# Page-transpose schedule of the decode attention: K pages turned in pairs on even steps, with the matching bank waits and Vector-engine evictions moved

A Trainium2 kernel in raw Bass, reviewed for correctness before it was run.

## The reference

~~~python
import math
import jax
import jax.numpy as jnp
from jax import lax
import numpy as np
D_MODEL = 1024
BATCH = 1
SEQ = 512
DEPTH = 1
DEC_BATCH = 8
DEC_SEQ = 4
PAST_LEN = 2048
PAGE_SIZE = 128
N_HEADS = 8
HEAD_DIM = 64
D_ATTN = N_HEADS * HEAD_DIM
MOBA_BLOCK = 256
MOBA_TOPK = 3
Q_BLOCK = 128
N_GROUPS = 8
D_SGU = 512
GROUP_DIM = D_SGU // N_GROUPS
CHUNK = 128
N_BUCKETS = 32
MAX_DISTANCE = 128
EPS = 1e-6
LN_EPS = 1e-5
SPLIT_POINTS = (D_ATTN, 2 * D_ATTN, 3 * D_ATTN, 4 * D_ATTN, 4 * D_ATTN + D_SGU, 4 * D_ATTN + 2 * D_SGU, 4 * D_ATTN + 3 * D_SGU, 4 * D_ATTN + 3 * D_SGU + D_MODEL)
D_IN_PROJ = 4 * D_ATTN + 3 * D_SGU + 2 * D_MODEL
kernel_name = 'hybrid_moba_gmlp_decode_step'
def rmsnorm(x, g):
    xf = x.astype(jnp.float32)
    y = xf * lax.rsqrt(jnp.mean(xf * xf, axis=-1, keepdims=True) + EPS)
    return (y * g.astype(jnp.float32)).astype(x.dtype)
def layernorm(x, g, b):
    xf = x.astype(jnp.float32)
    mu = jnp.mean(xf, axis=-1, keepdims=True)
    var = jnp.mean(jnp.square(xf - mu), axis=-1, keepdims=True)
    y = (xf - mu) * lax.rsqrt(var + LN_EPS)
    return (y * g.astype(jnp.float32) + b.astype(jnp.float32)).astype(x.dtype)
def rel_bucket(dist):
    max_exact = N_BUCKETS // 2
    d = jnp.maximum(dist, 0)
    df = jnp.maximum(d, 1).astype(jnp.float32)
    log_b = max_exact + (jnp.log(df / max_exact) / math.log(MAX_DISTANCE / max_exact) * (N_BUCKETS - max_exact)).astype(jnp.int32)
    return jnp.where(d < max_exact, d, jnp.minimum(log_b, N_BUCKETS - 1))
def mixer_inputs(x, norm_g, w_in, ln_g, ln_b):
    b, s = x.shape[0], x.shape[1]
    h = rmsnorm(x, norm_g)
    proj = jnp.einsum('bsd,de->bse', h, w_in)
    q, k, v, g_a, u, v_s, g_b, m_a, m_b = jnp.split(proj, SPLIT_POINTS, axis=-1)
    q = q.reshape(b, s, N_HEADS, HEAD_DIM)
    k = k.reshape(b, s, N_HEADS, HEAD_DIM)
    v = v.reshape(b, s, N_HEADS, HEAD_DIM)
    u = jax.nn.gelu(u)
    v_s = layernorm(jax.nn.gelu(v_s), ln_g, ln_b)
    return q, k, v, g_a, u, v_s, g_b, m_a, m_b
def merge_branches(x, attn, sgu, g_a, g_b, m_a, m_b, w_pa, w_pb, w_o):
    b, s = x.shape[0], x.shape[1]
    y_a = attn.reshape(b, s, D_ATTN) * jax.nn.silu(g_a)
    y_b = sgu * jax.nn.silu(g_b)
    mixed = jax.nn.sigmoid(m_a) * jnp.einsum('bse,ed->bsd', y_a, w_pa) + jax.nn.sigmoid(m_b) * jnp.einsum('bse,ed->bsd', y_b, w_pb)
    return x + jnp.einsum('bsd,de->bse', mixed, w_o)
def moba_prompt(q, k, v, rel_table):
    b, s = q.shape[0], q.shape[1]
    n_blk = -(-s // MOBA_BLOCK)
    n_qb = s // Q_BLOCK
    pad = n_blk * MOBA_BLOCK - s
    kb = jnp.pad(k, ((0, 0), (0, pad), (0, 0), (0, 0))).reshape(b, n_blk, MOBA_BLOCK, N_HEADS, HEAD_DIM).transpose(0, 3, 1, 2, 4)
    vb = jnp.pad(v, ((0, 0), (0, pad), (0, 0), (0, 0))).reshape(b, n_blk, MOBA_BLOCK, N_HEADS, HEAD_DIM).transpose(0, 3, 1, 2, 4)
    k_mean = jnp.mean(kb.astype(jnp.float32), axis=3)
    q_pos = jnp.arange(s)
    q_blk = q_pos // MOBA_BLOCK
    gate = jnp.einsum('bshd,bhnd->bhsn', q.astype(jnp.float32), k_mean)
    gate = jnp.where(jnp.arange(n_blk)[None, :] < q_blk[:, None], gate, -jnp.inf)
    n_sel = min(MOBA_TOPK, n_blk)
    _, sel = lax.top_k(gate, n_sel)
    valid = sel < q_blk[None, None, :, None]
    def to_items(a):
        return a.reshape(b, N_HEADS, n_qb, Q_BLOCK, n_sel).transpose(0, 2, 1, 3, 4).reshape(b * n_qb, N_HEADS, Q_BLOCK, n_sel)
    q_items = q.reshape(b * n_qb, Q_BLOCK, N_HEADS, HEAD_DIM)
    b_idx = jnp.repeat(jnp.arange(b), n_qb)
    qb_idx = jnp.tile(jnp.arange(n_qb), b)
    table_t = rel_table.T.astype(jnp.float32)
    offs = jnp.arange(MOBA_BLOCK)
    h_ar = jnp.arange(N_HEADS)[:, None, None]
    scale = HEAD_DIM ** -0.5
    n_k_sel = n_sel * MOBA_BLOCK
    def step(args):
        q_i, sel_i, valid_i, bi, qbi = args
        kb_i = kb[bi]
        vb_i = vb[bi]
        pos_i = qbi * Q_BLOCK + jnp.arange(Q_BLOCK)
        own = (qbi * Q_BLOCK) // MOBA_BLOCK
        k_sel = kb_i[h_ar, sel_i].astype(jnp.float32)
        v_sel = vb_i[h_ar, sel_i].astype(jnp.float32)
        k_own = lax.dynamic_index_in_dim(kb_i, own, axis=1, keepdims=False).astype(jnp.float32)
        v_own = lax.dynamic_index_in_dim(vb_i, own, axis=1, keepdims=False).astype(jnp.float32)
        qf = q_i.astype(jnp.float32) * scale
        sel_pos = sel_i[..., None] * MOBA_BLOCK + offs
        own_pos = own * MOBA_BLOCK + offs
        s_sel = jnp.einsum('qhd,hqnkd->hqnk', qf, k_sel) + table_t[h_ar[..., None], rel_bucket(pos_i[None, :, None, None] - sel_pos)]
        s_sel = jnp.where(valid_i[..., None], s_sel, -jnp.inf).reshape(N_HEADS, Q_BLOCK, n_k_sel)
        s_own = jnp.einsum('qhd,hkd->hqk', qf, k_own) + table_t[:, rel_bucket(pos_i[:, None] - own_pos[None, :])]
        s_own = jnp.where(own_pos[None, None, :] <= pos_i[None, :, None], s_own, -jnp.inf)
        p = jax.nn.softmax(jnp.concatenate([s_sel, s_own], axis=-1), axis=-1)
        out = jnp.einsum('hqk,hqkd->qhd', p[..., :n_k_sel], v_sel.reshape(N_HEADS, Q_BLOCK, n_k_sel, HEAD_DIM)) + jnp.einsum('hqk,hkd->qhd', p[..., n_k_sel:], v_own)
        return out.astype(q.dtype)
    out = lax.map(step, (q_items, to_items(sel), to_items(valid), b_idx, qb_idx))
    return out.reshape(b, s, N_HEADS, HEAD_DIM)
def moba_sample(q, k, v, cache_k, cache_v, layer, page_table, rel_table):
    db, t = q.shape[0], q.shape[1]
    n_pages = page_table.shape[1]
    past = n_pages * PAGE_SIZE
    ppb = MOBA_BLOCK // PAGE_SIZE
    own = past // MOBA_BLOCK
    n_full = own
    r = past - own * MOBA_BLOCK
    q_pos = past + jnp.arange(t)
    table_t = rel_table.T.astype(jnp.float32)
    scale = HEAD_DIM ** -0.5
    qf = q.astype(jnp.float32) * scale
    offs = jnp.arange(MOBA_BLOCK)
    logit_parts = []
    k_loc, v_loc = k, v
    if r > 0:
        own_pages = page_table[:, own * ppb:]
        k_loc = jnp.concatenate([cache_k[layer, own_pages].reshape(db, r, N_HEADS, HEAD_DIM).astype(k.dtype), k], axis=1)
        v_loc = jnp.concatenate([cache_v[layer, own_pages].reshape(db, r, N_HEADS, HEAD_DIM).astype(v.dtype), v], axis=1)
    loc_pos = own * MOBA_BLOCK + jnp.arange(r + t)
    s_loc = jnp.einsum('bthd,bkhd->bhtk', qf, k_loc.astype(jnp.float32)) + table_t[:, rel_bucket(q_pos[:, None] - loc_pos[None, :])][None]
    s_loc = jnp.where(loc_pos[None, None, None, :] <= q_pos[None, None, :, None], s_loc, -jnp.inf)
    if n_full > 0:
        k_full = cache_k[layer, page_table[:, :n_full * ppb]]
        k_mean = jnp.mean(k_full.astype(jnp.float32).reshape(db, n_full, ppb * PAGE_SIZE, N_HEADS, HEAD_DIM), axis=2)
        gate = jnp.einsum('bthd,bnhd->bhtn', q.astype(jnp.float32), k_mean)
        n_sel = min(MOBA_TOPK, n_full)
        _, sel = lax.top_k(gate, n_sel)
        page_idx = sel[..., None] * ppb + jnp.arange(ppb)
        phys = page_table[jnp.arange(db)[:, None, None, None, None], page_idx]
        h6 = jnp.arange(N_HEADS)[None, :, None, None, None, None]
        rows = jnp.arange(PAGE_SIZE)
        n_k_sel = n_sel * MOBA_BLOCK
        k_sel = cache_k[layer, phys[..., None], rows, h6].reshape(db, N_HEADS, t, n_k_sel, HEAD_DIM).astype(jnp.float32)
        v_sel = cache_v[layer, phys[..., None], rows, h6].reshape(db, N_HEADS, t, n_k_sel, HEAD_DIM).astype(jnp.float32)
        sel_pos = (sel[..., None] * MOBA_BLOCK + offs).reshape(db, N_HEADS, t, n_k_sel)
        h4 = jnp.arange(N_HEADS)[None, :, None, None]
        s_sel = jnp.einsum('bthd,bhtkd->bhtk', qf, k_sel) + table_t[h4, rel_bucket(q_pos[None, None, :, None] - sel_pos)]
        p = jax.nn.softmax(jnp.concatenate([s_sel, s_loc], axis=-1), axis=-1)
        out = jnp.einsum('bhtk,bhtkd->bthd', p[..., :n_k_sel], v_sel) + jnp.einsum('bhtk,bkhd->bthd', p[..., n_k_sel:], v_loc.astype(jnp.float32))
    else:
        p = jax.nn.softmax(s_loc, axis=-1)
        out = jnp.einsum('bhtk,bkhd->bthd', p, v_loc.astype(jnp.float32))
    return out.astype(q.dtype)
def sgu_prompt(u, v_n, w_s, b_s):
    b, s = u.shape[0], u.shape[1]
    nc = s // CHUNK
    vg = v_n.reshape(b, nc, CHUNK, N_GROUPS, GROUP_DIM)
    w = jnp.tril(w_s)
    z = jnp.einsum('gts,bcsgd->bctgd', w, vg) + b_s.T[None, None, :, :, None]
    return u * z.reshape(b, s, D_SGU)
def sgu_sample(u, v_n, w_s, b_s):
    b, t = u.shape[0], u.shape[1]
    vg = v_n.reshape(b, t, N_GROUPS, GROUP_DIM)
    w = jnp.tril(w_s[:, :t, :t])
    z = jnp.einsum('gts,bsgd->btgd', w, vg) + b_s[:, :t].T[None, :, :, None]
    return u * z.reshape(b, t, D_SGU)
def setup_inputs(seed: int = 0) -> dict:
    key = jax.random.key(seed)
    ks = jax.random.split(key, 18)
    n_pages = PAST_LEN // PAGE_SIZE
    n_used = DEC_BATCH * n_pages
    n_phys = (5 * n_used) // 4
    nrm = jax.random.normal
    f32 = jnp.float32
    x_prompt = nrm(ks[0], (BATCH, SEQ, D_MODEL), f32)
    x_sample = nrm(ks[1], (DEC_BATCH, DEC_SEQ, D_MODEL), f32)
    cache_k = nrm(ks[2], (DEPTH, n_phys, PAGE_SIZE, N_HEADS, HEAD_DIM), f32)
    cache_v = nrm(ks[3], (DEPTH, n_phys, PAGE_SIZE, N_HEADS, HEAD_DIM), f32)
    page_table = jax.random.permutation(ks[4], n_phys)[:n_used].reshape(DEC_BATCH, n_pages).astype(jnp.int32)
    rel_bias = 0.5 * nrm(ks[5], (N_BUCKETS, N_HEADS), f32)
    norm_g = 1.0 + 0.1 * nrm(ks[6], (DEPTH, D_MODEL), f32)
    w_in = nrm(ks[7], (DEPTH, D_MODEL, D_IN_PROJ), f32) * D_MODEL ** -0.5
    sgu_ln_g = 1.0 + 0.1 * nrm(ks[8], (DEPTH, D_SGU), f32)
    sgu_ln_b = 0.02 * nrm(ks[9], (DEPTH, D_SGU), f32)
    w_s = nrm(ks[10], (DEPTH, N_GROUPS, CHUNK, CHUNK), f32) * CHUNK ** -0.5
    b_s = 1.0 + 0.1 * nrm(ks[11], (DEPTH, N_GROUPS, CHUNK), f32)
    w_pa = nrm(ks[12], (DEPTH, D_ATTN, D_MODEL), f32) * D_ATTN ** -0.5
    w_pb = nrm(ks[13], (DEPTH, D_SGU, D_MODEL), f32) * D_SGU ** -0.5
    w_o = nrm(ks[14], (DEPTH, D_MODEL, D_MODEL), f32) * D_MODEL ** -0.5
    final_norm_g = 1.0 + 0.1 * nrm(ks[15], (D_MODEL,), f32)
    return {'x_prompt': x_prompt, 'x_sample': x_sample, 'cache_k': cache_k, 'cache_v': cache_v,
            'page_table': page_table, 'rel_bias': rel_bias, 'norm_g': norm_g, 'w_in': w_in,
            'sgu_ln_g': sgu_ln_g, 'sgu_ln_b': sgu_ln_b, 'w_s': w_s, 'b_s': b_s,
            'w_pa': w_pa, 'w_pb': w_pb, 'w_o': w_o, 'final_norm_g': final_norm_g}
def reference(x_prompt, x_sample, cache_k, cache_v, page_table, rel_bias, norm_g, w_in, sgu_ln_g, sgu_ln_b, w_s, b_s, w_pa, w_pb, w_o, final_norm_g):
    xp, xs = x_prompt, x_sample
    k_p_rows, v_p_rows, k_s_rows, v_s_rows, sgu_rows = [], [], [], [], []
    for l in range(DEPTH):
        q, k, v, g_a, u, v_n, g_b, m_a, m_b = mixer_inputs(xp, norm_g[l], w_in[l], sgu_ln_g[l], sgu_ln_b[l])
        attn = moba_prompt(q, k, v, rel_bias)
        sgu = sgu_prompt(u, v_n, w_s[l], b_s[l])
        xp = merge_branches(xp, attn, sgu, g_a, g_b, m_a, m_b, w_pa[l], w_pb[l], w_o[l])
        k_p_rows.append(k)
        v_p_rows.append(v)
        q, k, v, g_a, u, v_n, g_b, m_a, m_b = mixer_inputs(xs, norm_g[l], w_in[l], sgu_ln_g[l], sgu_ln_b[l])
        attn = moba_sample(q, k, v, cache_k, cache_v, l, page_table, rel_bias)
        sgu = sgu_sample(u, v_n, w_s[l], b_s[l])
        xs = merge_branches(xs, attn, sgu, g_a, g_b, m_a, m_b, w_pa[l], w_pb[l], w_o[l])
        k_s_rows.append(k)
        v_s_rows.append(v)
        sgu_rows.append(v_n)
    y_prompt = rmsnorm(xp, final_norm_g)
    y_sample = rmsnorm(xs, final_norm_g)
    k_prompt_new = jnp.stack(k_p_rows)
    v_prompt_new = jnp.stack(v_p_rows)
    k_sample_new = jnp.stack(k_s_rows)
    v_sample_new = jnp.stack(v_s_rows)
    sgu_v_sample_new = jnp.stack(sgu_rows)
    return (y_prompt, y_sample, k_prompt_new, v_prompt_new, k_sample_new, v_sample_new, sgu_v_sample_new)
_drawn_inputs = setup_inputs
def setup_inputs(seed=0):
    import zlib
    import numpy as np
    out = dict(_drawn_inputs(seed))
    spreads = {}
    factors = {'cache_k': 3.185, 'cache_v': 2.94, 'sgu_ln_b': 2.893, 'b_s': 2.74}
    for name, (base, spread) in spreads.items():
        noise = np.random.default_rng([zlib.crc32(name.encode()), seed]).standard_normal(out[name].shape)
        drawn = base * np.exp(spread * noise) if base else spread * noise
        out[name] = jnp.asarray(drawn.astype(out[name].dtype))
    for name, factor in factors.items():
        out[name] = (out[name] * factor).astype(out[name].dtype)
    return out
~~~

## The kernel before

This version passed the check below.

Parts that the change does not touch are left out, as marked.

~~~python
import math
from contextlib import ExitStack
import numpy as np
import concourse.bass as bass
from concourse import mybir
F32 = mybir.dt.float32
F32R = mybir.dt.float32r
I32 = mybir.dt.int32
ALU = mybir.AluOpType
ACT = mybir.ActivationFunctionType
AX = mybir.AxisListType
P = 128
DM = 1024
SEQ = 512
NB = 8
TD = 4
NSR = NB * TD
ROWS = SEQ + NSR
HALF = ROWS // 2
KC = DM // P
NH = 8
HD = 64
DA = NH * HD
PAIRS = DA // P
PAST = 2048
PG = 128
NPG = PAST // PG
PAGES = NB * NPG
TOPK = 3
NBUCK = 32
MAXD = 128
EPS = 1e-6
LN_EPS = 1e-5
UNIT = 8.0
NEG = -1e30
GELU_C = math.sqrt(2.0 / math.pi)
GELU_S = math.sqrt(0.044715)
VLEN = 384
KR = 5
VR_ = 4
KB = 6
N_QKV = 12
T_GA, T_GMA, T_GV, T_GU, T_GB, T_GMB, T_PB, T_PA, T_WO = 12, 16, 24, 28, 32, 36, 44, 48, 52
COLUMN = (list(range(0, 12)) + list(range(12, 16)) + list(range(28, 36)) + list(range(20, 24))
          + list(range(16, 20)) + list(range(24, 28)) + list(range(36, 44)))
N_TILES = 60
GA, GB, GMA, GU, GV, GMB = 0, 4, 8, 16, 20, 16
LAG = 20
CLOSE = {28: 132, 29: 133, 30: 134, 31: 137}
EXTRA = 116
STEPS = 144
def bucket(d):
# ... lines 53 to 55 left out
    half = NBUCK // 2
    return min(half + int(math.log(d / half) / math.log(MAXD / half) * (NBUCK - half)), NBUCK - 1)
def onehot(dists):
    e = np.zeros((NBUCK, len(dists)), np.float32)
# ... lines 60 to 63 left out
C_ID, C_SUM, C_OWN, C_PAIR, C_TRI, C_FLIP = 0, 128, 256, 260, 262, 326
C_KEPT = 326
C_COLS = 454
I_E15, I_ELOC, I_EVEC, I_VMASK, I_LOCM = 0, 512, 640, 1024, 1408
I_COLS = 1664
T_TRIL, T_REP, T_DIAG = 0, 128, 160
T_COLS = 192
# ... lines 71 to 95 left out
def matmuls_before(n):
    if n <= T_PB:
        return 2 * n
    return 2 * T_PB + 4 * min(n - T_PB, 8) + 2 * max(n - T_WO, 0)
def evictions_before(n):
    return min(n, T_PB) + max(n - T_WO, 0)
def values_step(q):
    return CLOSE.get(q, 4 * q + LAG)
# ... lines 104 to 107 left out
def build(nc, x_p, x_s, cache_k, cache_v, page_table, rel_bias, norm_g, w_in, ln_g, ln_b, w_s, b_s, w_pa, w_pb,
          w_o, fin_g, cst, ini, sgc, y_p, y_s, k_p, v_p, k_s, v_s, sgu_s):
    with ExitStack() as ctx:
# ... lines 111 to 118 left out
        def sem(name):
            return ctx.enter_context(nc.semaphore(name))
        x_at = top[0]
        XH = sb("XH", [P, KC, ROWS], F32R)
        XL = sb("XL", [P, KC, ROWS], F32R)
        WRAW = sb("WRAW", [P, 2, KC, 2 * P])
        WH = sb("WH", [P, 2, KC, P], F32R)
        WL = sb("WL", [P, 2, KC, P], F32R)
        kv_at = top[0]
        KRAW = sb("KRAW", [P, KR, DA])
        KT = sb("KT", [P, KB, PAIRS, P])
        v_at = top[0]
        VRAW = sb("VRAW", [P, VR_, DA])
        qk_at = top[0]
        QT = sb("QT", [P, PAIRS, ROWS])
        KTS = sb("KTS", [P, PAIRS, ROWS])
        VROW = sb("VROW", [P, 4, DA])
        TPH = sb("TPH", [P, NH, 2 * P])
        APX = sb("APX", [P, 2, SEQ])
        APT = sb("APT", [P, 2, SEQ])
        g_at = top[0]
        G = sb("G", [P, 24, ROWS])
        TG = sb("TG", [P, 2, ROWS])
        CST = sb("CST", [P, C_KEPT])
        PTB = sb("PTB", [1, PAGES], I32)
        QC = sb("QC", [P, NB, PAIRS, 32])
        LOCS = sb("LOCS", [32, NB, 32])
        B15 = at("B15", [P, P], F32, top[0] - 4 * NB * 32)[96:128, :]
        VS = sb("VS", [P, DA])
        SC = sb("SC", [P, 4 * P])
        PT = sb("PT", [P, 4, P])
        SCL = sb("SCL", [32, 32])
        PLT = sb("PLT", [P, 32])
        OTS = sb("OTS", [P, P])
        ATS = sb("ATS", [P, PAIRS, NSR])
        KP = sb("KP", [P, 2, 4])
        R = sb("R", [P, 24])
        GS = sb("GS", [P, 24])
        CM1 = sb("CM1", [P, 8, 8])
        CM2 = sb("CM2", [P, 8, 8])
        RANK = sb("RANK", [P, 8])
        SEL = sb("SEL", [P, 8])
        BMX = sb("BMX", [P, 16])
        M1 = sb("M1", [P, 1])
        NEGM = sb("NEGM", [P, 1])
        OWN = sb("OWN", [P, 4, 2])
        OWS = sb("OWS", [P, 4])
        EB = sb("EB", [P, 4])
        L2 = sb("L2", [P, 5])
        LT = sb("LT", [P, 1])
        RL = sb("RL", [P, 1])
        LMX0 = sb("LMX0", [P, NB])
        LMX = sb("LMX", [P, NB])
        SS = sb("SS", [P, 8])
        MS = sb("MS", [P, 8])
        RSTD = sb("RSTD", [P, 8])
        NHALF = sb("NHALF", [P, 1])
        NMX = sb("NMX", [P, 2])
        PLS = sb("PLS", [P, 2])
        assert top[0] <= nc.sbuf_usable_end, (top[0], nc.sbuf_usable_end)
        o = g_at
        XR = at("XR", [P, 5, DM], F32, o); o += 5 * DM * 4
        GBC = at("GBC", [P, DM], F32, o); o += DM * 4
        JUNK = at("JUNK", [P, DM], F32, o); o += DM * 4
        INI = at("INI", [NBUCK, I_COLS], F32, o); o += I_COLS * 4
        TAB = at("TAB", [NBUCK, NH], F32, o); o += NH * 4
        TB = at("TB", [NBUCK, TD, P], F32, o); o += TD * P * 4
        VEC = at("VEC", [NH, VLEN], F32, o); o += VLEN * 4
        TREV = at("TREV", [P, NH, 2 * P], F32, o); o += NH * 2 * P * 4
        FLIP = at("FLIP", [P, P], F32, o); o += P * 4
        assert o <= g_at + 24 * ROWS * 4
        RS = at("RS", [P, 4, 4, P], F32, g_at + GB * ROWS * 4)
        VT = at("VT", [P, 2, ROWS], F32, g_at + GMA * ROWS * 4)
        RSS = at("RSS", [NSR, 4, P], F32, g_at + (GMA + 2) * ROWS * 4)
        o = qk_at
        YBH = at("YBH", [P, PAIRS, ROWS], F32R, o); o += PAIRS * ROWS * 4
        YBL = at("YBL", [P, PAIRS, ROWS], F32R, o); o += PAIRS * ROWS * 4
        mh_at = o
        VEX = at("VEX", [P, 8, DA], F32, o)
        VN = at("VN", [P, 4, DA], F32, o); o += 4 * DA * 4
        VNS = at("VNS", [NSR, DA], F32, o); o += DA * 4
        WSR = at("WSR", [P, NH, P], F32, o); o += NH * P * 4
        TZ = at("TZ", [P, 2, PAIRS, P], F32, o - NH * P * 4)
        WST = at("WST", [P, NH, P], F32, o); o += NH * P * 4
        WSB = at("WSB", [NSR, NH, NSR], F32, o); o += NH * NSR * 4
        LNG = at("LNG", [P, DA], F32, mh_at - PAIRS * ROWS * 4)
        LNB = at("LNB", [P, DA], F32, mh_at - PAIRS * ROWS * 4 + DA * 4)
        BSB = at("BSB", [P, PAIRS, P], F32, o)
        SGC = at("SGC", [P, T_COLS], F32, o); o += PAIRS * P * 4
        BST = at("BST", [P, 2, 8], F32, o); o += 64
        assert o <= g_at, (o, g_at)
        MH = at("MH", [P, KC, ROWS], F32R, mh_at)
        ML = at("ML", [P, KC, ROWS], F32R, kv_at)
        assert kv_at + 4 * KC * ROWS <= v_at
        FX = [at(f"FX{r}", [P, DM], F32, (x_at + 8704 + 4096 * r) if r < 2 else (x_at + 17408 + 8704 + 4096 * (r - 2)) if r < 4 else v_at)
              for r in range(5)]
        FG = at("FG", [P, DM], F32, v_at + 4096)
        FJ = at("FJ", [P, DM], F32, g_at + GB * ROWS * 4)
        FT = 16
        BK = [ctx.enter_context(nc.psum_tensor(f"BK{i}", [P, 512], F32)) for i in range(8)]
        SCB, OUT = BK[4], BK[5]
        MB = [BK[0], BK[1], BK[6], BK[7]]
        IDN = CST[:, C_ID:C_ID + P]
        SUM = CST[:, C_SUM:C_SUM + P]
        TRI = CST[:, C_TRI:C_TRI + 64].rearrange("p (n m) -> p n m", n=8)
        vec_d = nc.dram_tensor("vec_scratch", [NH, VLEN], F32, kind="Internal").ap()
# ... lines 225 to 237 left out
        loc_pe, loc_ok, lmx_pe, lmx_ok = sem("loc_pe"), sem("loc_ok"), sem("lmx_pe"), sem("lmx_ok")
        kt_pe, kt_act, kt_dve, sc_pe = sem("kt_pe"), sem("kt_act"), sem("kt_dve"), sem("sc_pe")
        r_ok, gm_pe, gm_ev, eb_ok, ex_ok = sem("r_ok"), sem("gm_pe"), sem("gm_ev"), sem("eb_ok"), sem("ex_ok")
        pt_pe, pt_ev, lm_pe, lm_ev = sem("pt_pe"), sem("pt_ev"), sem("lm_pe"), sem("lm_ev")
# ... lines 242 to 267 left out
        def _(sp):
# ... lines 269 to 324 left out
            for t in range(STEPS):
                if t + KR < PAGES:
                    load_k(t + KR)
                if t % 8 == 2:
# ... lines 329 to 338 left out
                if t == 133:
                    for i in range(EXTRA + 8, PAGES):
                        load_v(i)
                if t == 134:
# ... lines 343 to 355 left out
            for m in range(26, N_TILES // 2):
                load_w(m)
                if m == 26:
                    sp.wait_ge(pv_pe, PAGES)
                    sp.dma_start(FX[4][0:NSR, :], x_s.rearrange("b t d -> (b t) d")).then_inc(fx_ld, 16)
                    sp.dma_start(FG[:], bass.AP(fin_g.tensor, fin_g.offset, [[0, P], [1, DM]])).then_inc(fg_ld, 16)
# ... lines 362 to 371 left out
        def _(pe):
# ... lines 373 to 416 left out
                last.then_inc(xt_pe, 1)
            def rows(n):
                i = n - 4
                pe.wait_ge(pj_ev[0], n + 1)
                pe.wait_ge(pj_ev[1], n + 1)
                wait(pe, rs_ev, i - 1)
                bp, bs = BK[4 + 2 * (i % 2)], BK[5 + 2 * (i % 2)]
                src = KTS[:, n - 4] if n < 8 else VT[:, n % 2]
                for r in range(4):
                    pe.transpose(bp[:, r * P:(r + 1) * P], src[:, r * P:(r + 1) * P], IDN)
                pe.transpose(bs[0:NSR, 0:P], src[:, SEQ:ROWS], IDN).then_inc(rows_pe, 1)
            def flip(x):
                if x == 0:
                    pe.wait_ge(trev_ld, 16)
                    pe.wait_ge(flip_ld, 16)
                    pe.wait_ge(tab_ok, 1)
                wait(pe, tph_ok, x - 1)
                mm(BK[2 + x % 2][:], FLIP[:], TREV[:, 2 * x:2 * x + 2, :], start=True, stop=True).then_inc(flip_pe, 1)
            for u in range(6):
                turn_x(u)
            pe.wait_ge(xt_lo, 6)
            for n in range(N_QKV):
                first = half(n, 0)
                if n == 0:
                    for u in range(6, 10):
                        run(first, 2 if u > 7 else 1)
                        turn_x(u)
                run(first)
                if n == 0:
                    pe.wait_ge(xt_lo, 10)
                if n == 1:
                    pe.wait_ge(tb_ok, 1)
                    for t in range(TD):
                        mm(BK[2][:, 0:P], TB[:, t, :], INI[:, I_E15 + t * P:I_E15 + (t + 1) * P], start=(t == 0), stop=(t == 3))
                    for t in range(TD):
                        mm(BK[3][0:32, 0:32], TB[:, t, 0:32], INI[:, I_ELOC + t * 32:I_ELOC + (t + 1) * 32], start=(t == 0), stop=(t == 3))
                    mm(BK[3][0:NH, 64:64 + VLEN], TAB[:], INI[:, I_EVEC:I_EVEC + VLEN], start=True, stop=True).then_inc(tab_pe, 1)
                if n - 1 >= 4:
                    rows(n - 1)
                if n in (5, 6):
                    flip(2 * (n - 5))
                    flip(2 * (n - 5) + 1)
                if n == 9:
                    pe.wait_ge(qc_ok, 4)
                    pe.wait_ge(tph_ok, 4)
                    for b in range(NB):
                        for c in range(PAIRS):
                            last = mm(BK[3][0:32, b * 32:(b + 1) * 32], QC[:, b, c, :], KTS[:, c, SEQ:ROWS], start=(c == 0), stop=(c == PAIRS - 1))
                    last.then_inc(loc_pe, 1)
                if n == 10:
                    pe.wait_ge(loc_ok, 1)
                    mm(BK[2][:, 0:NB], SUM, LMX0[:], start=True, stop=True).then_inc(lmx_pe, 1)
                run(half(n, 1))
            rows(N_QKV - 1)
            pe.wait_ge(lmx_ok, 1)
            def turn_page(i):
                pe.wait_ge(k_ld[i % KR], 16 * (i // KR + 1))
                if i % 2 == 0:
                    wait(pe, kt_act, i // 2)
                    if i >= 18 and i % 16 == 2:
                        pe.wait_ge(gm_ev, i // 16)
                    if i >= 20 and i % 16 == 4:
                        pe.wait_ge(pt_ev, i // 16)
                    if i >= 38 and i % 16 == 6:
                        pe.wait_ge(ot_ev, i // 16 - 1)
                else:
                    wait(pe, kt_dve, i // 2)
                    if i >= 21 and i % 16 == 5:
                        pe.wait_ge(lm_ev, i // 16)
                for c in range(PAIRS):
                    last = pe.transpose(BK[2 + i % 2][:, c * P:(c + 1) * P], KRAW[:, i % KR, c * P:(c + 1) * P], IDN)
                last.then_inc(kt_pe, 1)
            def page_scores(q):
                b, x = q // 4, q % 4
                pe.wait_ge(kt_act, 2 * q + 2)
                pe.wait_ge(kt_dve, 2 * q + 2)
                if x == 0:
                    wait(pe, ex_ok, b)
                for c in range(PAIRS):
                    for j in range(4):
                        last = mm(SCB[32 * j:32 * j + 32, x * P:(x + 1) * P], QC[:, b, c, :], KT[:, (4 * q + j) % KB, c, :],
                                  start=(c == 0), stop=(c == PAIRS - 1))
                last.then_inc(sc_pe, 1)
            def page_values(v):
                b, p = v // NPG, v % NPG
                place, loads, _ = value_place(v)
                vals = VRAW[:, place] if place < VR_ else VEX[:, place - VR_]
                pe.wait_ge(v_ld[place], 16 * loads)
                if p == 0:
                    pe.wait_ge(pt_ev, b + 1)
                    wait(pe, ots_ok, b)
                j, x = p % 4, p // 4
                for c in range(PAIRS):
                    last = mm(OUT[32 * c:32 * c + 32, 0:P], PT[:, x, 32 * j:32 * j + 32], vals[:, c * P:(c + 1) * P],
                              start=(p == 0), stop=False)
                last.then_inc(pv_pe, 1)
                if p == NPG - 1:
                    pe.wait_ge(lm_ev, b + 1)
                    for c in range(PAIRS):
                        last = mm(OUT[32 * c:32 * c + 32, 0:P], PLT[:], VS[:, c * P:(c + 1) * P], start=False, stop=True)
                    last.then_inc(lv_pe, 1)
            def other_bank(t):
                if t % 2 == 1:
                    pe.wait_ge(kt_act, min(t // 2 + 1, 64))
                else:
                    pe.wait_ge(kt_dve, min(t // 2, 64))
                return BK[2 + (t + 1) % 2]
            def gate_sums(b, t):
                bk = other_bank(t)
                pe.wait_ge(r_ok, b + 1)
                mm(bk[:, 0:24], SUM, R[:], start=True, stop=True).then_inc(gm_pe, 1)
            def turn_probs(b, t):
                bk = other_bank(t)
                pe.wait_ge(ex_ok, b + 1)
                for x in range(4):
                    last = pe.transpose(bk[:, x * P:(x + 1) * P], SC[:, x * P:(x + 1) * P], IDN)
                last.then_inc(pt_pe, 1)
            def turn_local(b, t):
                bk = other_bank(t)
                pe.transpose(bk[0:32, 64:96], SCL[:], IDN[0:32, 0:32])
                mm(bk[:, 0:5], SUM, L2[:], start=True, stop=True, skip_group_check=True).then_inc(lm_pe, 1)
            def turn_out(b, t):
                bk = other_bank(t)
                pe.wait_ge(ots_ok, b + 1)
                pe.wait_ge(pt_ev, min(b + 2, NB))
                pe.transpose(bk[:, 0:P], OTS[:], IDN).then_inc(ot_pe, 1)
            def prompt_scores(i):
                c, y = i // 4, i % 4
                if i == 0:
                    pe.wait_ge(lmx_ok, 1)
                wait(pe, av_ev, i)
                n = (y + 1) * P
                for k0 in range(0, n, 256):
                    k1 = min(k0 + 256, n)
                    for e in range(2):
                        hd = slice(e * HD, (e + 1) * HD)
                        last = mm(BK[6 + e][:, k0:k1], QT[hd, c, y * P:(y + 1) * P], KTS[hd, c, k0:k1], start=True, stop=True)
                last.then_inc(ps_pe, 1)
            def prompt_turn(i):
                pe.wait_ge(ap_ok, 2 * i + 2)
                for e in range(2):
                    for j in range(i % 4 + 1):
                        last = pe.transpose(BK[6 + e][:, j * P:(j + 1) * P], APX[:, e, j * P:(j + 1) * P], IDN)
                last.then_inc(at_pe, 1)
            def prompt_values(i):
                c, y = i // 4, i % 4
                pe.wait_ge(a0_ok, i + 1)
                pe.wait_ge(a1_ok, i + 1)
                for j in range(y + 1):
                    for e in range(2):
                        hd = slice(e * HD, (e + 1) * HD)
                        last = mm(BK[6][hd, 0:P], VROW[:, j, c * P + e * HD:c * P + (e + 1) * HD], APT[:, e, j * P:(j + 1) * P],
                                  start=(j == 0), stop=(j == y))
                last.then_inc(av_pe, 1)
            def turn_mixing():
                pe.wait_ge(sgw_ld, 32)
                for g in range(NH):
                    last = pe.transpose(BK[6 + g // 4][:, g % 4 * P:(g % 4 + 1) * P], WSR[:, g, :], IDN)
                last.then_inc(wst_pe, 1)
            def sample_mixing():
                pe.wait_ge(wst_ok, 1)
                rep = SGC[:, T_REP:T_REP + 32]
                wst = WST[:]
                mm(BK[6][0:32, 0:256], rep, bass.AP(wst.tensor, wst.offset, [list(wst.ap[0]), [P, NH], [0, NB], [1, TD]]),
                   start=True, stop=True).then_inc(wsb_pe, 1)
            def turn_gated(r):
                n = P if r < 4 else NSR
                pe.wait_ge(ge_dve, 8)
                if r < 2:
                    pe.wait_ge(wsb_ok, 1)
                else:
                    pe.wait_ge(vr_ev, r - 1)
                for c in range(PAIRS):
                    last = pe.transpose(BK[6 + r % 2][0:n, c * P:(c + 1) * P], G[:, GV + c, r * P:r * P + n], IDN)
                last.then_inc(vr_pe, 1)
            def spatial(r):
                pe.wait_ge(vn_ok, r + 1)
                pe.wait_ge(vr_ev, min(r + 4, 5))
                wait(pe, z_ev, r - 1)
                bk = BK[6 + (r + 1) % 2]
                for g in range(NH):
                    e, c = g % 2, g // 2
                    if r < 4:
                        last = mm(bk[e * HD:(e + 1) * HD, c * P:(c + 1) * P], VN[:, r, g * HD:(g + 1) * HD], WST[:, g, :],
                                  start=True, stop=True, skip_group_check=True)
                    else:
                        last = mm(bk[e * HD:(e + 1) * HD, c * 32:c * 32 + 32], VNS[:, g * HD:(g + 1) * HD], WSB[:, g, :],
                                  start=True, stop=True, skip_group_check=True)
                last.then_inc(z_pe, 1)
            def filling():
                for n in range(N_QKV, T_PB):
                    yield from half(n, 0)
                    yield from half(n, 1)
                for n in range(T_PB, T_PA):
                    for x in range(2):
                        for h in range(2):
                            if n == T_PB and x == 0 and h == 0:
                                pe.wait_ge(ybl_ok, 1)
                            yield from branch(n, x, h, 4 * (n - T_PB) + 2 * x + h, YBH, YBL)
                for n in range(T_PA, T_WO):
                    for x in range(2):
                        for h in range(2):
                            if n == T_PA and x == 0:
                                pe.wait_ge(yal_ok, h + 1)
                            yield from branch(n, x, h, 16 + 4 * (n - T_PA) + 2 * x + h, XH, XL)
            fill = filling()
            for t in range(STEPS):
                if t < PAGES:
                    turn_page(t)
                run(fill, 2)
                if t % 4 == 0 and 4 <= t <= PAGES:
                    page_scores(t // 4 - 1)
                for q in range(NPG * NB // 4):
                    if t == values_step(q):
                        for v in range(4 * q, 4 * q + 4):
                            page_values(v)
                if t % 16 == 1 and t > 16 and t < 144:
                    gate_sums(t // 16 - 1, t)
                if t % 16 == 3 and t > 16 and t < 144:
                    turn_probs(t // 16 - 1, t)
                if t % 16 == 4 and t > 16 and t < 144:
                    turn_local(t // 16 - 1, t)
                if t % 16 == 5 and t > 32:
                    turn_out(t // 16 - 2, t)
                if t == 139:
                    turn_out(NB - 1, t)
                if t % 4 == 0 and 20 <= t < 84:
                    prompt_turn(t // 4 - 5)
                if t % 4 == 1 and 21 <= t < 85:
                    prompt_values(t // 4 - 5)
                if t % 4 == 2 and 18 <= t < 82:
                    prompt_scores(t // 4 - 4)
                if t == 87:
                    turn_mixing()
                if t == 89:
                    sample_mixing()
                if t in (90, 92, 94, 96, 98):
                    turn_gated((t - 90) // 2)
                if t in (100, 102, 104, 106, 108):
                    spatial((t - 100) // 2)
                run(fill, 2)
            run(fill, 999)
            def out_rows(u):
                kk, r = u // 5, u % 5
                n = P if r < 4 else NSR
                wait(pe, h_ok, u - 3)
                for j in range(4):
                    last = pe.transpose(BK[4 + u % 4][0:n, j * P:(j + 1) * P], G[:, FT + 4 * kk + j, r * P:r * P + n], IDN)
                last.then_inc(fr_pe, 1)
            pe.wait_ge(mb_ev[0], 8)
            pe.wait_ge(mb_ev[1], 8)
            for n in range(T_WO, N_TILES):
                if n == T_WO:
                    pe.wait_ge(mx_lo, 15)
                run(half(n, 0, MH, ML))
                if n == T_WO:
                    pe.wait_ge(mx_lo, 16)
                if n == T_WO + 4:
                    pe.wait_ge(pj_ev[0], evictions_before(n))
                    pe.wait_ge(pj_ev[1], evictions_before(n))
                    for u in range(5):
                        out_rows(u)
                run(half(n, 1, MH, ML))
            pe.wait_ge(pj_ev[0], evictions_before(N_TILES))
            pe.wait_ge(pj_ev[1], evictions_before(N_TILES))
            for u in range(5, 10):
                out_rows(u)
        @block.scalar
        def _(act):
            def copy(o, i):
                return act.activation(o, i, ACT.Copy)
            def split_hi(n):
                m = n // 2
                act.wait_ge(w_ld[m % 2], w_need(m))
                wait(act, pj, matmuls_before(n - 1) if n > 1 else 0)
                copy(WH[:, n % 2], WRAW[:, m % 2, :, n % 2 * P:(n % 2 + 1) * P]).then_inc(w_hi, 1)
            def squares(r):
# ... lines 694 to 715 left out
            for n in range(N_QKV):
# ... lines 717 to 729 left out
                split_hi(n + 2)
            def page_out(i):
                act.wait_ge(kt_pe, i + 1)
                wait(act, sc_pe, (i - KB) // 4 + 1)
# ... lines 734 to 791 left out
            def mix_high(e):
# ... lines 793 to 796 left out
                if e == 0:
                    act.wait_ge(pv_pe, PAGES)
                copy(MH[:, j, cols], G[:, GMA + j, cols]).then_inc(mx_hi, 1)
            for t in range(STEPS):
# ... lines 801 to 808 left out
                if t % 4 == 0 and t > 128:
                    split_hi(T_PB + 2 + (t - 132) // 4)
                if t % 2 == 0 and t < PAGES:
                    page_out(t)
                if t % 4 == 1 and 53 <= t < 85:
                    gelu_square((t - 53) // 4)
# ... lines 815 to 848 left out
        def _(dve):
# ... lines 850 to 941 left out
            rows_out(N_QKV - 1)
            def page_out(i):
                dve.wait_ge(kt_pe, i + 1)
                wait(dve, sc_pe, (i - KB) // 4 + 1)
                dve.tensor_copy(KT[:, i % KB], BK[3][:].rearrange("p (c n) -> p c n", c=PAIRS)).then_inc(kt_dve, 1)
            def silu(n, h):
                k = n - T_GA if n < T_GMA else 4 + n - T_GB
# ... lines 949 to 1017 left out
            def prompt_max(i):
                c, n = i // 4, (i % 4 + 1) * P
                w = min(n, 2 * P)
                dve.wait_ge(ps_pe, i + 1)
                if i == 0:
# ... lines 1023 to 1074 left out
                n = P if r < 4 else NSR
                dst = VN[:, r, :] if r < 4 else VNS[:]
                dve.wait_ge(vrs_ok, r + 1)
                dve.wait_ge(vr_ev, r + 1)
                dve.scalar_tensor_tensor(out=dst, in0=dst, scalar=RSTD[0:n, r:r + 1], in1=LNB[0:n], op0=ALU.mult, op1=ALU.add).then_inc(vn_ok, 1)
            def spatial(r):
                dve.wait_ge(z_pe, r + 1)
                if r == 0:
                    dve.wait_ge(bs_ld, 32)
                    dve.wait_ge(ug_ok, 4)
                bk = BK[6 + (r + 1) % 2]
                if r < 4:
                    tz, gb = TZ[:, r % 2], G[:, GB:GB + 4, r * P:(r + 1) * P]
                    dve.tensor_tensor(tz, bk[:].rearrange("p (c n) -> p c n", c=PAIRS), BSB[:], ALU.add).then_inc(z_ev, 1)
                else:
                    tz, gb = TZ[:, 0, :, 0:32], G[:, GB:GB + 4, SEQ:ROWS]
                    bsv = BSB[:, :, 0:TD]
                    dve.tensor_tensor(tz.rearrange("p c (b t) -> p c b t", t=TD), bk[:, 0:128].rearrange("p (c b t) -> p c b t", c=PAIRS, t=TD),
                                      bass.AP(bsv.tensor, bsv.offset, [list(bsv.ap[0]), [P, PAIRS], [0, NB], [1, TD]]), ALU.add).then_inc(z_ev, 1)
                dve.wait_ge(z_ev, r + 1)
                dve.scalar_tensor_tensor(out=gb, in0=tz, scalar=0.5, in1=gb, op0=ALU.mult, op1=ALU.mult).then_inc(yb_ok, 1)
            def mixed_b(e):
                n, x, h = T_PB + e // 4, e % 4 // 2, e % 2
                dve.wait_ge(pj, matmuls_before(T_PB) + e + 1)
                g = G[:, GMB + mix_column(mix_tile(n), x), h * HALF:(h + 1) * HALF]
                dve.scalar_tensor_tensor(out=g, in0=g, scalar=1.0, in1=MB[e % 4][:, 0:HALF], op0=ALU.add, op1=ALU.mult).then_inc(mb_ev[e % 4], 1)
            def mixed_a(e):
                n, x, h = T_PA + e // 4, e % 4 // 2, e % 2
                j = mix_column(mix_tile(n), x)
                cols = slice(h * HALF, (h + 1) * HALF)
                dve.wait_ge(pj, matmuls_before(T_PA) + e + 1)
                if e == 0:
                    for bank in range(4):
                        dve.wait_ge(mb_ev[bank], 4)
                g = G[:, GMA + j, cols]
                dve.scalar_tensor_tensor(out=g, in0=g, scalar=1.0, in1=MB[e % 4][:, 0:HALF], op0=ALU.add, op1=ALU.mult).then_inc(mb_ev[e % 4], 1)
                dve.wait_ge(mb_ev[e % 4], 4 + e // 4 + 1)
                dve.tensor_tensor(g, g, G[:, GMB + j, cols], ALU.add).then_inc(mix_ok, 1)
            def mix_low(e):
                n, x, h = T_PA + e // 4, e % 4 // 2, e % 2
                j = mix_column(mix_tile(n), x)
                cols = slice(h * HALF, (h + 1) * HALF)
                dve.wait_ge(mx_hi, e + 1)
                dve.tensor_tensor(ML[:, j, cols], G[:, GMA + j, cols], f32(MH[:, j, cols]), ALU.subtract).then_inc(mx_lo, 1)
            for t in range(STEPS):
                n = N_QKV + t // 4
                if t % 4 == 0 and 4 <= t <= 128:
                    if T_GA <= n - 1 < T_GMA or T_GB <= n - 1 < T_GMB:
                        silu(n - 1, 1)
                    split_lo(n + 1)
                if t % 4 == 2 and t < 128 and (T_GA <= n < T_GMA or T_GB <= n < T_GMB):
                    silu(n, 0)
                if t % 4 == 0 and t > 128:
                    split_lo(T_PB + 2 + (t - 132) // 4)
                if t == 138:
                    scale_out(NB - 1)
                if t == 140:
                    sample_out(NB - 1)
                    dve.wait_ge(ot_ev, NB)
                    dve.tensor_tensor(G[:, GA:GA + 4, SEQ:ROWS], G[:, GA:GA + 4, SEQ:ROWS], ATS[:], ALU.mult).then_inc(ya_ok, 1)
                if t == 142:
                    dve.wait_ge(yah_ok, 2)
                    dve.tensor_tensor(XL[:, 0:4, SEQ:ROWS], G[:, GA:GA + 4, SEQ:ROWS], f32(XH[:, 0:4, SEQ:ROWS]), ALU.subtract).then_inc(yal_ok, 1)
                if t % 16 == 2 and t >= 34:
                    scale_out(t // 16 - 2)
                if t % 16 == 5 and t >= 20 and t < 144:
                    local_out(t // 16 - 1)
                if t % 2 == 1 and t < PAGES:
                    page_out(t)
                if t % 4 == 2 and 22 <= t < 86:
                    prompt_gate(t // 4 - 5)
                if t % 16 == 6 and t >= 38:
                    sample_out(t // 16 - 2)
                if t % 16 == 0 and t >= 16 and t < 144:
                    block_sums(t // 16 - 1)
                if t % 16 == 1 and t >= 16 and t < 144:
                    choose(t // 16 - 1)
                if t % 4 == 2 and 18 <= t < 82:
                    prompt_max(t // 4 - 4)
                if t % 4 == 3 and 19 <= t < 83:
                    prompt_norm(t // 4 - 4)
                if t % 4 == 0 and 20 <= t < 84:
                    prompt_out(t // 4 - 5)
                if t % 4 == 1 and 53 <= t < 85:
                    gelu_inner((t - 53) // 4)
                if t % 4 == 3 and 55 <= t < 87:
                    gelu_outer((t - 55) // 4)
                if t % 4 == 1 and 85 <= t < 101:
                    gate_product((t - 85) // 4)
                if t == 88:
                    mask_mixing()
                if t == 89:
                    mask_sample_mixing()
                if t in (91, 93, 95, 97, 99):
                    norm_rows((t - 91) // 2)
                if t in (92, 94, 96, 98, 100):
                    norm_scale((t - 92) // 2)
                if t in (101, 103, 105, 107, 109):
                    spatial((t - 101) // 2)
                if t == 111:
                    dve.wait_ge(ybh_ok, 1)
                    dve.tensor_tensor(YBL[:], G[:, GB:GB + 4, :], f32(YBH[:]), ALU.subtract).then_inc(ybl_ok, 1)
                if t == 130:
                    dve.wait_ge(yah_ok, 1)
                    dve.tensor_tensor(XL[:, 0:4, 0:SEQ], G[:, GA:GA + 4, 0:SEQ], f32(XH[:, 0:4, 0:SEQ]), ALU.subtract).then_inc(yal_ok, 1)
                if t >= 129:
                    mixed_b(t - 129)
            for n in range(T_PA, T_WO):
                if n % 2:
                    split_lo(n + 1)
                for e in range(4 * (n - T_PA), 4 * (n - T_PA) + 4):
                    if e == 0:
                        mixed_b(15)
                    mixed_a(e)
                    if e > 0:
                        mix_low(e - 1)
            mix_low(15)
            def residual(u):
                kk, r = u // 5, u % 5
                n = P if r < 4 else NSR
                dve.wait_ge(fr_pe, u + 1)
                if u == 0:
                    dve.wait_ge(fx_ld, 16 * 5)
                hx = FX[r][0:n, 512 * kk:512 * kk + 512]
                dve.scalar_tensor_tensor(out=hx, in0=BK[4 + u % 4][0:n, :], scalar=0.25, in1=hx, op0=ALU.mult, op1=ALU.add).then_inc(h_ok, 1)
            for n in range(T_WO, N_TILES):
                if n + 1 < N_TILES:
                    split_lo(n + 1)
                if n == T_WO + 4:
                    for u in range(5):
                        residual(u)
            for u in range(5, 10):
                residual(u)
            for r in range(5):
                n = P if r < 4 else NSR
                dve.wait_ge(fss_ok, r + 1)
# ... lines 1211 to 1256 left out
_INS = ["x_prompt", "x_sample", "cache_k", "cache_v", "page_table", "rel_bias", "norm_g", "w_in", "sgu_ln_g", "sgu_ln_b",
        "w_s", "b_s", "w_pa", "w_pb", "w_o", "final_norm_g"]
_OUTS = [(1, SEQ, DM), (NB, TD, DM), (1, 1, SEQ, NH, HD), (1, 1, SEQ, NH, HD), (1, NB, TD, NH, HD), (1, NB, TD, NH, HD), (1, NB, TD, DA)]
def kernel(**inputs):
# ... lines 1261 to 1266 left out
    for name, a in named:
        arrays[f"in_{name}"] = a
        args.append(nc.dram_tensor(f"in_{name}", a.shape, mybir.dt.from_np(a.dtype), kind="ExternalInput").ap())
    for i, shape in enumerate(_OUTS):
        args.append(nc.dram_tensor(f"out_{i}", shape, F32, kind="ExternalOutput").ap())
# ... lines 1272 to 1275 left out
~~~

## The change

The tensor engine now transposes two K pages back to back on every even step, one into `BK[2]` and one into `BK[3]`, instead of one page per step. The Vector engine's eviction of the odd page moves to the same even step, so both copies can run side by side and `KT` fills sooner. Since page t+1 now occupies `BK[3]` when `turn_local` borrows that bank, `other_bank` waits for one more odd eviction. The guard on `lm_ev` moves from page 5 to page 7 of each group of 16.

~~~diff
--- before.py
+++ after.py
@@ -480,9 +480,9 @@
                     if i >= 38 and i % 16 == 6:
                         pe.wait_ge(ot_ev, i // 16 - 1)
                 else:
                     wait(pe, kt_dve, i // 2)
-                    if i >= 21 and i % 16 == 5:
+                    if i >= 23 and i % 16 == 7:
                         pe.wait_ge(lm_ev, i // 16)
                 for c in range(PAIRS):
                     last = pe.transpose(BK[2 + i % 2][:, c * P:(c + 1) * P], KRAW[:, i % KR, c * P:(c + 1) * P], IDN)
                 last.then_inc(kt_pe, 1)
@@ -518,9 +518,9 @@
             def other_bank(t):
                 if t % 2 == 1:
                     pe.wait_ge(kt_act, min(t // 2 + 1, 64))
                 else:
-                    pe.wait_ge(kt_dve, min(t // 2, 64))
+                    pe.wait_ge(kt_dve, min(t // 2 + 1, 64))
                 return BK[2 + (t + 1) % 2]
             def gate_sums(b, t):
                 bk = other_bank(t)
                 pe.wait_ge(r_ok, b + 1)
@@ -620,10 +620,11 @@
                                 pe.wait_ge(yal_ok, h + 1)
                             yield from branch(n, x, h, 16 + 4 * (n - T_PA) + 2 * x + h, XH, XL)
             fill = filling()
             for t in range(STEPS):
-                if t < PAGES:
+                if t % 2 == 0 and t < PAGES:
                     turn_page(t)
+                    turn_page(t + 1)
                 run(fill, 2)
                 if t % 4 == 0 and 4 <= t <= PAGES:
                     page_scores(t // 4 - 1)
                 for q in range(NPG * NB // 4):
@@ -1138,10 +1139,10 @@
                 if t % 16 == 2 and t >= 34:
                     scale_out(t // 16 - 2)
                 if t % 16 == 5 and t >= 20 and t < 144:
                     local_out(t // 16 - 1)
-                if t % 2 == 1 and t < PAGES:
-                    page_out(t)
+                if t % 2 == 0 and t < PAGES:
+                    page_out(t + 1)
                 if t % 4 == 2 and 22 <= t < 86:
                     prompt_gate(t // 4 - 5)
                 if t % 16 == 6 and t >= 38:
                     sample_out(t // 16 - 2)
~~~

## The check

The check is the build for the chip, then a run in the instruction-level simulator with its race detector on. The run must end, and the outputs must be finite and agree with the reference within bounds. The ways it can end:

A. it passes
B. a data race: two accesses to the same memory (SBUF, PSUM or DRAM) that nothing orders, a PSUM bank conflict among them
C. a semaphore race: a wait that different increments can meet, or an increment or clear that is not ordered with a wait and can change what the wait sees
D. deadlock or hang: instructions wait on each other for ever, whether the build finds the cycle, the simulator stops, or the run times out
E. NaN or inf turns up in an output or on the way
F. wrong values: finite, but they differ from the reference by more than the check allows
G. a read of memory that was never written or still holds another tile's data, or an access out of bounds
H. the build refuses the kernel: no space, an operand or instruction that the hardware rules do not allow, or a check of the builder such as low-precision accumulation
I. the chip stops the program with an error

## The review, before the run

**Bank `BK[2]` (even pages, `gate_sums`, `turn_probs`, `turn_out`).** The borrowers run at odd t and wait for `kt_act >= t // 2 + 1`, which covers page t-1. Later even pages wait on `gm_ev` (i%16==2), `pt_ev` (i%16==4) and `ot_ev` (i%16==6). The memory ordering is unchanged and complete.

**Bank `BK[3]` (odd pages, `turn_local`).** At t=20, pages 20 and 21 are already turned. The new wait `kt_dve >= t // 2 + 1` = 11 covers pages 1 to 21. The next odd page is 23, which waits `lm_ev >= 1`. At t=132 the `min(..., 64)` cap holds. No race.

**`KT` ring, KB=6.** `page_out(4q+5)` needs `sc_pe >= q`, that is `page_scores(q-1)`, issued at step 4q. At step 4q+4, pages 4q to 4q+5 fill six distinct slots. Safe.

**`KRAW` and `k_ld`.** Page t+1 is wanted one step earlier, but the load loop runs five pages ahead. The visible code leaves slack, although the value-load waits are not shown.

**Start of the loop.** `BK[3]` was last used by the local scores. The waits on `loc_ok`, `tph_ok` and `lmx_ok` precede page 1.

**Engine order, Vector against Tensor.** This is the risky part. `page_out(t + 1)` now sits in the even step and waits `kt_pe >= t + 2`. Both `turn_page(t)` and `turn_page(t + 1)` must therefore finish before the Vector engine goes on. Anything those two transposes wait for must come earlier in the Vector stream.

- i%16==2 needs `gm_ev`, apparently from `choose` at step t%16==1. That is earlier, so it is safe.
- i%16==4 needs `pt_ev`. The visible Vector loop has no probability eviction, so this is presumably Scalar work, and its order is unchanged.
- i%16==7 needs `lm_ev`, from `local_out` at t%16==5. That is earlier, so it is safe.
- i%16==6 needs `ot_ev`. The evictor is `sample_out`, called at `t % 16 == 6 and t >= 38`. In program order that call comes after the moved `page_out(t + 1)` of the same step.

Numbers for the first occurrence:

1. The tensor engine issues `turn_out(0)` at t=37 into `BK[2]`.
2. At t=38 it enters `turn_page(38)` and waits `ot_ev >= 38 // 16 - 1` = 1.
3. The Vector engine at t=38 reaches `page_out(39)` first and waits `kt_pe >= 40`.
4. `kt_pe` stands at 38 (pages 0 to 37), because page 38 is held by the `ot_ev` wait.
5. `sample_out(0)`, which would raise `ot_ev` to 1, is queued behind `page_out(39)`.

Each engine waits for the other. The Scalar engine then stops at `page_out(38)` on `kt_pe >= 39`, and the load queue runs out of free `KRAW` slots.

In the earlier version step 38 had no Vector `page_out`. `sample_out(0)` ran there and page 39 was evicted at step 39, so the cycle did not exist.

The body of `sample_out` is not shown. The tail at t=140 calls `sample_out(NB - 1)`, then `dve.wait_ge(ot_ev, NB)`, then reads `ATS`. That is this kernel's idiom for a same-engine read-after-write, as with `z_ev` in `spatial`. It points to `sample_out` writing `ATS` and incrementing `ot_ev` on the Vector engine. The cycle would vanish only if the Scalar engine raised `ot_ev`.

**Other Vector work moved behind `page_out`.** `block_sums`, `prompt_gate`, `prompt_max` and `prompt_out` feed tensor work that follows both transposes of their step. They close no cycle.

**Numerics, shapes and space.** No operand, dtype or allocation changes.

**Least trusted place:** the position of `page_out(t + 1)` ahead of `sample_out` in the even Vector step.

A 6%, B 2%, C 1%, D 88%, E 0.5%, F 1%, G 0.5%, H 0.5%, I 0.5%.

Forecast: D.

## The result

The version deadlocked.

~~~text
DeadlockException: Deadlock detected!
simulate(): machine quiescent with 14 timeline(s) still parked — deadlock:
  core 0 I-10584: parked on SemWait { wait: SyncWait { sync_type: semaphore, id: 201, ant_name: Some("var_ok"), wait_mode: sem_ge_imm, wait_value: Some(1), wait_reg: None }, receive_overhead_ns: 35 }
  core 0 I-10586: parked on DeviceAcquire { device: Engine { engine: Pool, component: WAIT_STAGE }, role: OTHER, parts: DeviceParts { mask: 65535, mode: 0 } }
  core 0 I-10702: parked on SemWait { wait: SyncWait { sync_type: semaphore, id: 161, ant_name: Some("kt_pe"), wait_mode: sem_ge_imm, wait_value: Some(39), wait_reg: None }, receive_overhead_ns: 0 }
  core 0 I-4225: parked on DeviceAcquire { device: Engine { engine: PE, component: WAIT_STAGE }, role: OTHER, parts: DeviceParts { mask: 65535, mode: 0 } }
  core 0 I-4225: parked on SemWait { wait: SyncWait { sync_type: semaphore, id: 178, ant_name: Some("ot_ev"), wait_mode: sem_ge_imm, wait_value: Some(1), wait_reg: None }, receive_overhead_ns: 29 }
  core 0 I-4226: parked on DeviceAcquire { device: Engine { engine: PE, component: WAIT_STAGE }, role: OTHER, parts: DeviceParts { mask: 65535, mode: 0 } }
  core 0 I-4227: parked on DeviceAcquire { device: Engine { engine: PE, component: WAIT_STAGE }, role: OTHER, parts: DeviceParts { mask: 65535, mode: 0 } }
  core 0 I-4228: parked on DeviceAcquire { device: Engine { engine: PE, component: WAIT_STAGE }, role: OTHER, parts: DeviceParts { mask: 65535, mode: 0 } }
  core 0 I-4231: parked on DeviceAcquire { device: Engine { engine: PE, component: WAIT_STAGE }, role: OTHER, parts: DeviceParts { mask: 65535, mode: 0 } }
  core 0 I-8524: parked on SemWait { wait: SyncWait { sync_type: semaphore, id: 161, ant_name: Some("kt_pe"), wait_mode: sem_ge_imm, wait_value: Some(39), wait_reg: None }, receive_overhead_ns: 4 }
  core 0 I-9530: parked on SemWait { wait: SyncWait { sync_type: semaphore, id: 161, ant_name: Some("kt_pe"), wait_mode: sem_ge_imm, wait_value: Some(40), wait_reg: None }, receive_overhead_ns: 11 }
  Core 0: DVE waits for PE, PE waits for DVE.
  Core 0: DVE is stuck at I-9530 (EventSemaphore, just before kernel.py:947): kt_pe (Sem161) is 38 and must be >= 40. PE I-4228 (Matmult, kernel.py:487) would add 1, but comes 3 instructions after I-4225, where PE is stuck; 89 more instructions would add to it.
  Core 0: PE is stuck at I-4225 (Matmult, kernel.py:487): ot_ev (Sem178) is 0 and must be >= 1. DVE I-9538 (TensorCopy, kernel.py:1017) would add 1, but comes 5 instructions after I-9530, where DVE is stuck; 7 more instructions would add to it.
[cut]
~~~

## The repair

A later version passed the same check. Against the failing version:

~~~diff
--- before.py
+++ after.py
@@ -1138,19 +1138,19 @@
                     dve.tensor_tensor(XL[:, 0:4, SEQ:ROWS], G[:, GA:GA + 4, SEQ:ROWS], f32(XH[:, 0:4, SEQ:ROWS]), ALU.subtract).then_inc(yal_ok, 1)
                 if t % 16 == 2 and t >= 34:
                     scale_out(t // 16 - 2)
                 if t % 16 == 5 and t >= 20 and t < 144:
                     local_out(t // 16 - 1)
                 if t % 2 == 0 and t < PAGES:
                     page_out(t + 1)
                 if t % 4 == 2 and 22 <= t < 86:
                     prompt_gate(t // 4 - 5)
-                if t % 16 == 6 and t >= 38:
+                if t % 16 == 5 and t >= 37:
                     sample_out(t // 16 - 2)
                 if t % 16 == 0 and t >= 16 and t < 144:
                     block_sums(t // 16 - 1)
                 if t % 16 == 1 and t >= 16 and t < 144:
                     choose(t // 16 - 1)
                 if t % 4 == 2 and 18 <= t < 82:
                     prompt_max(t // 4 - 4)
                 if t % 4 == 3 and 19 <= t < 83:
                     prompt_norm(t // 4 - 4)
~~~

## Why

The fault is the new place of the odd-page eviction in the Vector stream:

```
if t % 2 == 0 and t < PAGES:
    page_out(t + 1)
```

It now stands ahead of `sample_out` in the same even step. `sample_out` was still called at `if t % 16 == 6 and t >= 38:`.

**The two streams in code order at step 38**

- Tensor engine: step 37 issues `turn_out(0, 37)`. Step 38 issues `turn_page(38)` and then `turn_page(39)`. For i = 38, `turn_page` executes `pe.wait_ge(ot_ev, i // 16 - 1)`, a wait for `ot_ev` >= 1. Page 39 can only follow page 38.
- Vector engine: in step 38, `page_out(39)` comes first and executes `dve.wait_ge(kt_pe, i + 1)`, a wait for 40. `prompt_gate(4)` follows, and then `sample_out(0)`.

By then `kt_pe` counts pages 0 to 37, which is 38. The Vector engine needs two more increments, from pages 38 and 39. Page 38 needs `ot_ev` = 1. The instruction that raises `ot_ev` stands behind the Vector engine's own wait, so neither engine can move.

The tool reports this cycle. `kt_pe (Sem161) is 38 and must be >= 40`, with the next increment on the tensor engine behind its stuck instruction. `ot_ev (Sem178) is 0 and must be >= 1`, with `DVE I-9538 (TensorCopy, kernel.py:1017)` behind I-9530. One raise plus the `7 more instructions` makes eight, one for each of the NB batches. The other semaphore waits in the printed part, two on `kt_pe` >= 39 and one on `var_ok`, are not part of the two-engine cycle that the tool names.

In the version before, the Vector engine evicted odd pages on odd steps. At step 38 it had no `page_out`, so `sample_out(0)` ran, page 38 was released, and page 39 was evicted at step 39. By the same count, the calls at t = 54, 70, 86, 102 and 118 would also close a cycle, but the run stopped at the first. At t = 134 there is no page left to evict.

**The repair**

One line changes: `if t % 16 == 5 and t >= 37:`. The index `t // 16 - 2` is the same at t = 37 as at t = 38, so the same batches are handled. `sample_out(0)` now stands in step 37, before `page_out(39)` in step 38.

The transpose it depends on, `turn_out(0, 37)`, comes before `turn_page(38)` on the tensor engine. Its visible waits are for `ots_ok`, which `scale_out(0)` at step 34 appears to raise, and for `pt_ev` and `kt_act`. The raise of `ot_ev` therefore no longer stands behind the Vector wait for pages 38 and 39. This cures the cycle: the bank guard on `ot_ev` stays in place, and only the place of `sample_out` in the Vector stream changes.

The paired `turn_page` calls, the `lm_ev` guard at `i % 16 == 7`, the stronger `kt_dve` wait in `other_bank` and the moved `page_out` are all kept in the version that passed. So the check found no fault in any of them by itself.

**Not settled**

The body of `sample_out` is not printed. The tool's line 1017 also falls in a part left out. That `sample_out` holds the raise rests on the tool's counts (five instructions behind the stuck wait, eight raises in all), on the idiom at t = 140, and on the fact that moving this call alone removed the deadlock. The tool output is cut, and the engines behind the remaining parked waits are not all named.

## On a chip

It would hang on a chip as well, because both waits are real semaphore waits in engine streams that issue in order and neither can be satisfied. The Trainium skill, "Debugging Trainium Hangs", gives an unsatisfiable set of semaphore waits as a cause of kernel hangs, and "TensorE: Matmul & The Clock Gate" states that the Vector queue is strict FIFO and that matmuls keep program order; no chip run is shown.

## The review in hindsight

The review forecast D and named the cycle that the tool reported. The deciding step was to treat the moved `page_out(t + 1)` as a wait on both transposes of the step, then to list the four `i % 16` guards inside `turn_page` and find where each one is raised. `gm_ev` and `lm_ev` passed that test, `pt_ev` was presumed to be Scalar work, and `ot_ev` failed it.

The numbers match the run: `kt_pe` at 38 against a wait for 40, and `ot_ev` at 0 against a wait for 1.

The engine that raises `ot_ev` was inferred from the wait after `sample_out(NB - 1)` at t = 140, and the review marked this as the one condition on which the cycle depended. The tool confirmed it with a Vector-engine TensorCopy. The bank, ring and guard checks that the review called safe are consistent with the repaired version, which keeps those lines and passed.

## What to carry to other kernels

When an in-order engine is made to wait earlier for another engine's work, list the waits that this work itself carries and check that every raise made by the first engine still stands ahead of the moved wait in its stream; follow raises made on other engines back to see whether they in turn wait on the first. Do this for each guarded residue of the loop index and work out the first trip with real counts, since here one residue in sixteen could close the cycle, and not before step 38. On an in-order engine the wait for the second item of a pair also waits for the first item's guards, so when that wait moves up, a raise that stood just ahead of it may have to move up too.
